# A change to a kernel

A Trainium2 kernel in raw Bass. Each change is traced through the code before it is run; then its result is given, and at the end why.

## The inputs

From the reference program:

~~~python
D_MODEL = 1024
BATCH = 1
SEQ = 1024
DEPTH = 1
GLA_HEADS = 4
GLA_KEY_DIM = D_MODEL // 2
GLA_VALUE_DIM = D_MODEL
GLA_HEAD_K = GLA_KEY_DIM // GLA_HEADS
GLA_HEAD_V = GLA_VALUE_DIM // GLA_HEADS
GATE_RANK = 16
GATE_NORMALIZER = 16.0
CHUNK = 64
POOL_GROUPS = 4
POOL_WIDTH = D_MODEL // 2
POOL_GROUP_W = POOL_WIDTH // POOL_GROUPS
POOL_OUT_GROUP_W = D_MODEL // POOL_GROUPS
POOL_WINDOWS = (2, 4, 8, 16)
N_BRANCHES = 2
D_FF = -(-8 * D_MODEL // (3 * 256)) * 256
IN_WIDTH = 2 * GLA_KEY_DIM + 2 * GLA_VALUE_DIM + 2 * GATE_RANK + POOL_WIDTH + N_BRANCHES * D_MODEL
EPS = 1e-6
ML_HEADS = 4
ML_QK = 64
ML_V = 128
ML_CONV = 4
ML_CHUNK = 64
MLA_HEADS = 8
MLA_NOPE = 64
MLA_ROPE = 32
MLA_V = 64
MLA_Q_RANK = 256
MLA_KV_RANK = 128
ROPE_THETA = 10000.0
Q_BLOCK = 128
D_FF_2 = 4 * D_MODEL
ML_WIDTH = ML_HEADS * ML_V
MLA_WIDTH = MLA_HEADS * MLA_V
MIX_WIDTH = ML_WIDTH + MLA_WIDTH
QK_COLS = 2 * ML_HEADS * ML_QK
GATE_COLS = 2 * ML_HEADS
_drawn_inputs = setup_inputs
def setup_inputs(seed=0):
    out = dict(first_inputs(seed))
    for name, value in second_inputs(seed + 1).items():
        if name != "x":
            out[name + "_2"] = value
    return out
def setup_inputs(seed=0):
    import zlib
    import numpy as np
    out = dict(_drawn_inputs(seed))
    spreads = {}
    factors = {'b_decay_fwd': 3.6,
     'b_decay_bwd': 3.493,
     'conv_b_2': 23.009,
     'q_norm_2': 6.955,
     'kv_norm_2': 4.3,
     'ml_head_norm_2': 8.0}
    for name, (base, spread) in spreads.items():
        noise = np.random.default_rng([zlib.crc32(name.encode()), seed]).standard_normal(out[name].shape)
        drawn = base * np.exp(spread * noise) if base else spread * noise
        out[name] = jnp.asarray(drawn.astype(out[name].dtype))
    for name, factor in factors.items():
        out[name] = (out[name] * factor).astype(out[name].dtype)
    return out
~~~

## The kernel

This version passes the check below. Parts that the changes do not touch are left out, as marked.

~~~python
import itertools
from contextlib import ExitStack
import concourse.bass as bass
from concourse import mybir
ALU = mybir.AluOpType
ACT = mybir.ActivationFunctionType
AX = mybir.AxisListType
F32 = mybir.dt.float32
F32R = mybir.dt.float32r
I32 = mybir.dt.int32
BF16 = mybir.dt.bfloat16
P = 128
D = 1024
T = 1024
KT = D // P
HALF = 512
EPS = 1e-6
GH = 4
# ... lines 19 to 26 left out
VEC = {}
NVEC = 0
for _name, _n in VEC_ROWS:
    VEC[_name] = NVEC
    NVEC += _n
# ... lines 32 to 38 stand in the diff
U_IN2 = U_WO + KT
N_IN2 = 17
U_QKV = U_IN2 + N_IN2
U_WO2 = U_QKV + 16
U_END = U_WO2 + 2 + 2 * (KT - 2)
NORMS = [("mix", 0), ("ffn", 8), ("final", 8), ("mix2", 0), ("post_mix", 8),
         ("post_mix_b", 6), ("mlp", 0), ("post_mlp", 8)]
NORM_AT = {}
SQ_BASE = {}
_b = 0
for _i, (_name, _n) in enumerate(NORMS):
# ... lines 50 to 75 stand in the diff
for _u in range(U_END):
# ... lines 77 to 84 stand in the diff
BANK = (0, 1, 2, 3, 0, 2, 3)
RING = 4
HALF1 = (4, 4, 3)
PAIRS1 = [(c, t) for c in range(3) for t in range(HALF1[c])]
OUT1 = ((5, 6), (7, 0), (1, 2), (3, 4))
# ... lines 90 to 101 left out
AT = {pr: m for m, pr in enumerate(SEQ)}
OUTS_OF_PAIR = ("u2", "u3", "22", "11", "21", "12")
POSTS = [(0, "u2"), (1, "u2")] + [(p, what) for p in range(2) for what in OUTS_OF_PAIR[1:]]
POSTS += [(p, what) for p in range(2, N_PAIR) for what in OUTS_OF_PAIR]
POST_AT = {pw: n for n, pw in enumerate(POSTS)}
# ... lines 107 to 115 left out
    for first, versions, at, free in ((0, (1, 2, 3), [order.index(r) for r in range(7)], 7),
                                      (P2, (4, 5, 6, 7), [5, 1, 2, 0, 4, 3, 6], 7)):
# ... lines 118 to 137 left out
def nth(u):
    return u // 2 + 1
class Step:
    def __init__(self, c, s=0, i=0):
        self.c, self.s, self.i = c, s, i
    def __add__(self, k):
        return Step(self.c + k, self.s, self.i)
    def times(self, m, plus=0):
        v = self.c * m + plus
        return self.i * (self.s * m) + v if self.s else v
    @property
    def par(self):
        return self.c % 2
    def nth(self, plus=0):
        v = self.c // 2 + 1 + plus
        return self.i * (self.s // 2) + v if self.s else v
    def landed(self):
        return self.i * (8 * self.s) + LANDED[self.c] if self.s else LANDED[self.c]
SEMS = ("in_sum in_hi in_lo in_product in_first in_post t_fresh t_gained "
# ... lines 157 to 199 left out
def two_block_kernel(nc, A, out):
# ... lines 201 to 204 left out
    w_in = A["w_in"][0].rearrange("(k p) n -> p k n", p=P)
# ... lines 206 to 215 left out
    proj = dram("proj", (N_PROJ * P, T))
# ... lines 217 to 224 left out
    def tile_of(t, j, n=1):
        return t[j * P:(j + n) * P, :].rearrange("(k p) t -> p k t", p=P)
    with ctx:
        def sb(name, shape, dt=F32, c=ctx):
            return c.enter_context(nc.sbuf_tensor(name, shape, dt))
        S = {n: ctx.enter_context(nc.semaphore(n)) for n in SEMS}
# ... lines 231 to 248 left out
        PS = [ctx.enter_context(nc.psum_tensor(f"ps{i}", [P, T], F32)) for i in range(4)]
        acc = sb("acc", [P, KT, T])
        raw = sb("w_raw", [P, 2, KT * P])
        whi = sb("w_hi_t", [P, 2, KT * P], F32R)
        wlo = sb("w_lo_t", [P, 2, KT * P], F32R)
        stage = sb("stage", [P, 2, T])
        ssq = sb("ssq", [P, T])
        rstd = sb("rstd", [P, T])
        ident = sb("ident", [P, P])
        ones = sb("ones", [P, P])
# ... lines 259 to 272 left out
        with ExitStack() as s:
# ... lines 274 to 288 left out
            with ExitStack() as s2:
                h1hi = sb("h1hi", [P, KT, T], F32R, s2)
                h1lo = sb("h1lo", [P, KT, T], F32R, s2)
# ... lines 292 to 309 left out
        def at(name, shape, kb, dt=F32):
            return nc.alloc_sbuf_tensor_at(name, shape, dt, offset=LEFT + int(kb * KB))
# ... lines 312 to 348 left out
        gq, gk, gv, gr = acc[:, 0, :], acc[:, 1, :], acc[:, 2:4, :], acc[:, 6:8, :]
# ... lines 350 to 352 left out
        def load_unit(sp, u, src, nk=KT, parts=None):
# ... lines 354 to 378 left out
            pool.tensor_tensor(hi, r, ones[:, 0:1].to_broadcast([P, nk * P]), ALU.mult).then_inc(S["w_hi"], 1)
            pool.wait_ge(S["w_hi"], u.times(1, 1))
            pool.tensor_tensor(lo, r, hi.bitcast(F32), ALU.subtract).then_inc(S["w_split"], 1)
# ... lines 382 to 384 left out
        def split_unit(pool, u, nk=KT, pieces=1):
# ... lines 386 to 390 left out
            for s in cuts:
                ins = pool.tensor_tensor(whi[:, u.par, s], raw[:, u.par, s], ones[:, 0:1].to_broadcast([P, n]), ALU.mult)
            ins.then_inc(S["w_hi"], 1)
            pool.wait_ge(S["w_hi"], u.times(1, 1))
            for s in cuts:
                ins = pool.tensor_tensor(wlo[:, u.par, s], raw[:, u.par, s], whi[:, u.par, s].bitcast(F32), ALU.subtract)
            ins.then_inc(S["w_split"], 1)
        def split_hi(act, u):
            act.wait_ge(S["w_landed"][u.par], u.landed())
            act.wait_ge(S["unit_done"], u.times(1, -1))
            act.activation(whi[:, u.par, :], raw[:, u.par, :], ACT.Copy).then_inc(S["w_hi"], 1)
        def split_lo(pool, u):
            pool.wait_ge(S["w_hi"], u.times(1, 1))
            pool.tensor_tensor(wlo[:, u.par, :], raw[:, u.par, :], whi[:, u.par, :].bitcast(F32), ALU.subtract)\
                .then_inc(S["w_split"], 1)
        def mm_unit(pe, u, xhi, xlo, nk=KT, wait_k=None, pair=None, to=None, ks=None, w=None, begin=True, end=True,
                    halves=(0, 1), back=-1):
            pe.wait_ge(S["w_split"], u.times(1, 1))
            if pair is not None:
                pe.wait_ge(S["unit_out"][(u.c - 1) % 2], nth(u.c - 1))
            elif u.c >= 2:
                pe.wait_ge(S["unit_out"][u.par], u.nth(back))
# ... lines 413 to 425 left out
            if end:
                mm.then_inc(S["unit_done"], 1)
# ... lines 428 to 432 left out
        def norm_add(dve, name, k, src=None):
            m = SQ_BASE[name] + k
            sq = stage[:, m % 2, :] if src is None else src
            n = NORM_AT[name]
            dve.wait_ge(S["sq_done"], m + 1)
            if k == 0:
                if n:
                    dve.wait_ge(S["rstd_ready"], n)
                dve.tensor_copy(ssq[:, :], sq).then_inc(S["sq_added"], 1)
            else:
                dve.wait_ge(S["sq_added"], m)
                dve.tensor_tensor(ssq[:, :], ssq[:, :], sq, ALU.add).then_inc(S["sq_added"], 1)
        def sum_tokens(pe, pair, tiles):
            for c in range(C):
                for k, src in enumerate(tiles):
                    mm = pe.matmul(PS[pair][:, c * P:(c + 1) * P], src[:, c * P:(c + 1) * P], ones[:, :],
                                   start=(k == 0), stop=(k == len(tiles) - 1))
            return mm
        def spread_tokens(pe, pair, diagonal):
            for b in range(2):
                mm = pe.matmul(PS[pair][:, b * HALF:(b + 1) * HALF], ones[:, :],
# ... lines 454 to 458 left out
        def norm_sum(pe, name, nk, ps=2):
            pe.wait_ge(S["sq_added"], SQ_BASE[name] + nk)
            sum_tokens(pe, ps, [ssq]).then_inc(S["norm_sum"], 1)
        def norm_spread(pe, name, ps=2):
            pe.wait_ge(S["norm_mean"], 3 * (NORM_AT[name] + 1))
            spread_tokens(pe, ps, ssq).then_inc(S["norm_sum"], 1)
        def norm_mean(dve, name, nk, ps=2):
            n = NORM_AT[name] + 1
            dve.wait_ge(S["norm_sum"], 2 * n - 1)
            dve.tensor_scalar(tok(0), by_tile(PS[ps][:, :])[:, :, 0:1], 1.0 / (nk * P), EPS, ALU.mult, ALU.add)\
# ... lines 469 to 472 left out
            diagonal(dve, ssq[:, :], 0).then_inc(S["norm_mean"], 1)
        def norm_root(act, name, dst, ps=2):
            act.wait_ge(S["norm_sum"], 2 * (NORM_AT[name] + 1))
            act.activation(dst, PS[ps][:, :], ACT.Sqrt).then_inc(S["rstd_ready"], 1)
# ... lines 477 to 480 left out
        def scale_lo(dve, at, k, src, g, hi, lo):
            dve.wait_ge(S["hi_ready"], at + k + 1)
            dve.scalar_tensor_tensor(out=lo[:, k, :], in0=src, scalar=g, in1=hi[:, k, :].bitcast(F32),
                                     op0=ALU.mult, op1=ALU.subtract).then_inc(S["lo_ready"], 1)
        OPERAND = {"mix": 0, "mix2": 12}
        def lo_wait(pe, name):
            return lambda k: pe.wait_ge(S["lo_ready"], OPERAND[name] + k + 1)
        def no_wait(eng, k):
            pass
        def stores_before(u, first, before):
            f = first if first % 2 == u.par else first + 1
            return u.nth(-(f // 2 + 1) + before[u.par])
        def store_dve(dve, u, first, before, pair=None):
            dve.wait_ge(S["unit_done"], u.times(1, 1))
            if not (u.s == 0 and stores_before(u, first, before) == 0):
                v = stores_before(u, first, before)
                dve.wait_ge(S["stored"][u.par], v * 16)
            dve.tensor_tensor(stage[:, u.par, :], PS[u.par if pair is None else pair][:, :], rstd[:, :],
                              ALU.mult).then_inc(S["unit_out"][u.par], 1)
        def store_act(act, u, dst):
# ... lines 501 to 507 stand in the diff
        def all_stored(eng, counts):
            for i in range(2):
                eng.wait_ge(S["stored"][i], counts[i])
        N_CONST = 7
        def start_pool(pool):
            pool.memset(ident[:, :], 0.0).then_inc(S["consts_ready"], 1)
            pool.memset(ones[:, :], 1.0).then_inc(S["consts_ready"], 1)
# ... lines 515 to 552 left out
        def start_act(act):
# ... lines 554 to 564 left out
            act.dma_start(tile_of(x_d, 0, KT), acc[:, :, :]).then_inc(S["x_spilled"], 16)
# ... lines 566 to 572 left out
        w_lr = whi[:, 0, 0:HALF].rearrange("p (k c) -> p k c", k=KT)
# ... lines 574 to 579 left out
        def row_means(dve):
            dve.wait_ge(S["row_squared"], C)
            dve.tensor_scalar(tok(0), tok(0), 1.0 / D, EPS, ALU.mult, ALU.add).then_inc(S["norm_mean"], 1)
            dve.wait_ge(S["norm_mean"], 1)
            dve.reciprocal(tok(0), tok(0)).then_inc(S["norm_mean"], 1)
            dve.wait_ge(S["norm_mean"], 2)
            dve.wait_ge(S["consts_ready"], N_CONST)
            diagonal(dve, ssq[:, :], 0).then_inc(S["norm_mean"], 1)
# ... lines 588 to 594 stand in the diff
              .then_inc(S["lr_landed"], 16)
        def lr_split(pool):
            w = raw_lr.rearrange("p (k c) -> p k c", k=KT)
            pool.wait_ge(S["lr_landed"], 16)
            pool.tensor_tensor(w_lr[:, :, 0:32], w, ones[:, 0:KT].rearrange("p (k c) -> p k c", c=1)
                               .to_broadcast([P, KT, 32]), ALU.mult).then_inc(S["w_hi"], 1)
            pool.wait_ge(S["w_hi"], 1)
            pool.tensor_tensor(w_lr[:, :, 32:64], w, w_lr[:, :, 0:32].bitcast(F32), ALU.subtract)\
                .then_inc(S["w_split"], 1)
        def lr_unit(pe):
            pe.wait_ge(S["w_split"], 1)
            for k in range(KT):
                pe.wait_ge(S["lo_ready"], k + 1)
                for n, x in enumerate((h1hi, h1lo)):
# ... lines 609 to 612 left out
            mm.then_inc(S["unit_done"], 1)
        def first_operands_act(act):
            for k in range(KT):
                act.wait_ge(S["row_squared"], k + 1)
                scale_hi(act, k, acc[:, k, :], col("norm_mix", k), h1hi)
        def first_operands_dve(dve):
            for k in range(KT):
                scale_lo(dve, OPERAND["mix"], k, acc[:, k, :], col("norm_mix", k), h1hi, h1lo)
        T_OF = {3: 0, 1: 1, 2: 2, 5: 3}
        thi, tlo = ophi[:4], oplo[:4]
        t1, t2, t3, t4 = fresh[0], fresh[3], fresh[2], fresh[3]
        def piece(k, j):
            return acc[:, k, j * HALF:(j + 1) * HALF]
# ... lines 626 to 710 stand in the diff
            if r in IN_SUM_OF:
# ... lines 712 to 743 stand in the diff
            p, r = IN_SEQ[m]
            if r == 0 and p >= 2:
                pe.wait_ge(S["in_post"], IN_POST[p - 2, "12"])
            if r == 4:
                pe.wait_ge(S["in_first"], p + 1)
            if r == 5:
# ... lines 750 to 759 stand in the diff
                hi, lo = thi[T_OF[r]], tlo[T_OF[r]]
            else:
                pe.wait_ge(S["lo_ready"], KT)
                hi, lo = [part(t, *{0: (0, 0), 4: (1, 0), 6: (1, 1)}[r]) for t in (h1hi, h1lo)]
            out = in_bank(p, r)
            opens = r in ((0, 1, 2, 3))
            for k in range(4):
                wh, wl = in_ring(whi, m)[:, k * P:(k + 1) * P], in_ring(wlo, m)[:, k * P:(k + 1) * P]
                for i, (w, x) in enumerate(((wh, hi), (wh, lo), (wl, hi))):
                    mm = pe.matmul(out, w, x[:, k, :], start=(opens and k == 0 and i == 0), stop=(k == 3 and i == 2),
                                   skip_group_check=not opens)
# ... lines 771 to 779 stand in the diff
                    pe.wait_ge(S["in_post"], IN_POST[IN_LAST - 1, "12"])
                    decay(pe, 0, 0)
                in_product(pe, m)
        def in_first(act, p):
            act.wait_ge(S["in_product"], IN_AT[p, 0] + 1)
            if p < 2:
                act.wait_ge(S["t_fresh"], p + 1)
# ... lines 787 to 793 stand in the diff
            else:
                act.wait_ge(S["t_fresh"], i + 1)
            act.activation(thi[i][:, :, :], (t1, t2, t3, t4)[i][:, :, :], ACT.Copy).then_inc(S["hi_ready"], 1)
        def t1_gained(act):
            act.wait_ge(S["t_fresh"], 1)
            for k in range(4):
# ... lines 800 to 821 stand in the diff
                if m + 4 < N_IN_SEQ:
                    in_hi(act, m + 4)
        def t1_dve(dve):
            dve.wait_ge(S["w_split"], 1)
            dve.tensor_tensor(t1[:, :, :], part(acc, 0, 1), part(acc, 0, 0), ALU.subtract).then_inc(S["t_fresh"], 1)
        def t2_dve(dve):
            dve.wait_ge(S["t_gained"], 1)
            for k in range(4):
                ins = dve.scalar_tensor_tensor(out=t2[:, k, :], in0=part(acc, 1, 1)[:, k, :],
                                               scalar=col("norm_mix", 4 + k), in1=t1[:, k, :],
                                               op0=ALU.mult, op1=ALU.subtract)
            ins.then_inc(S["t_fresh"], 1)
        def t34_dve(dve, i):
            if i == 0:
                dve.wait_ge(S["t_fresh"], 2)
            else:
                dve.wait_ge(S["lo_ready"], KT + 2)
                dve.wait_ge(S["t_fresh"], 3)
            for k in range(4):
                ins = dve.scalar_tensor_tensor(out=(t3, t4)[i][:, k, :], in0=part(acc, i, 0)[:, k, :],
                                               scalar=col("norm_mix", 4 * i + k), in1=t2[:, k, :],
                                               op0=ALU.mult, op1=ALU.subtract)
            ins.then_inc(S["t_fresh"], 1)
        def t_lo(dve, i):
            dve.wait_ge(S["hi_ready"], KT + i + 1)
            dve.wait_ge(S["t_fresh"], max(2, i + 1))
            dve.tensor_tensor(tlo[i][:, :, :], (t1, t2, t3, t4)[i][:, :, :], thi[i][:, :, :].bitcast(F32),
                              ALU.subtract).then_inc(S["lo_ready"], 1)
        def lr_dve(dve):
            dve.wait_ge(S["unit_done"], U_IN + 1)
            dve.wait_ge(S["rstd_ready"], NORM_AT["mix"] + 1)
            dve.tensor_tensor(lrT, PS[3][0:64, :], rstd[0:64, :], ALU.mult).then_inc(S["unit_out"][0], 1)
# ... lines 854 to 891 stand in the diff
                    gate_min(dve, 0, 0)
                if p == IN_LAST and r == 6:
# ... lines 894 to 907 stand in the diff
        def mid_bank(i):
            return 1 if i == 1 else 0
        def mid_weights(sp, u):
            c0 = REST0 + (u - MID0) * P
            if u < N_IN:
                load_unit(sp, Step(u), w_in[:, :, c0:c0 + P])
            else:
                ya_wo_unit(sp, u - N_IN)
# ... lines 916 to 922 left out
        def scan_mask(dve):
            dve.wait_ge(S["cols_ready"], 1)
            dve.wait_ge(S["x_spilled"], 16)
            dve.wait_ge(S["in_post"], IN_POST[IN_LAST, "22"])
# ... lines 927 to 930 left out
        def gate_min(dve, h, d):
            n = 2 * h + d
            dve.wait_ge(S["z_log"], 3 * n + 1)
            if n == 0:
                dve.wait_ge(S["in_product"], IN_AT[IN_LAST, 5] + 1)
# ... lines 936 to 958 left out
        def gla_sp(sp):
            def qkv(h):
                sp.wait_ge(S["qk_weighted"], 8 * h)
                sp.dma_start(gq, proj[h * P:(h + 1) * P, :]).then_inc(S["qk_loaded"], 16)
                sp.dma_start(gk, proj[(4 + h) * P:(5 + h) * P, :]).then_inc(S["qk_loaded"], 16)
                sp.wait_ge(S["vt_ready"], 2 * h)
                sp.dma_start(gv, tile_of(proj, 8 + 2 * h, 2)).then_inc(S["v_loaded"], 16)
            def gate(h):
                if h:
                    sp.wait_ge(S["o_gate"], 4 * h)
                sp.dma_start(gr, tile_of(proj, 16 + 2 * h, 2)).then_inc(S["r_loaded"], 16)
            for i in range(2):
                sp.wait_ge(S["stored"][i], IN_STORED)
            gate(0)
            for h in range(GH):
                for i in range(MIDS):
                    u = Step(MID0 + MIDS * h + i)
                    if h == GH - 1 and i == MIDS - 1:
                        sp.wait_ge(S["o_lo"], 1)
                        sp.dma_start(ub, proj[25 * P:26 * P, :]).then_inc(S["u_loaded"], 16)
                    sp.wait_ge(S["unit_out"][u.par], u.nth())
                    sp.dma_start(proj[(MID_ROW + u.c) * P:(MID_ROW + u.c + 1) * P, :], stage[:, u.par, :])\
                      .then_inc(S["stored"][u.par], 16)
                    mid_weights(sp, u.c + 2)
                    if i == 2 and h < GH - 1:
                        qkv(h + 1)
                    if i == 2 and h == GH - 1:
                        sp.wait_ge(S["qk_weighted"], 8 * GH)
                        sp.wait_ge(S["vt_ready"], 2 * GH)
                        sp.wait_ge(S["o_stored"], 32 * (GH - 1))
                        for k in range(6):
                            sp.dma_start(oback[k], o_d[k * P:(k + 1) * P, :]).then_inc(S["o_back"][k // 5], 16)
                if h < GH - 1:
                    gate(h + 1)
# ... lines 993 to 999 stand in the diff
        def wup_sp(sp):
            sp.wait_ge(S["wup_zero"], 1)
            for r in (0, 32):
                sp.dma_start(wup[r:r + 16, 0, :], A["w_decay_up_fwd"][0]).then_inc(S["gla_loaded"], 16)
                sp.dma_start(wup[r + 16:r + 32, 1, :], A["w_decay_up_bwd"][0]).then_inc(S["gla_loaded"], 16)
        def gla_pe(pe):
# ... lines 1006 to 1011 left out
            def turn_v(h):
                pe.wait_ge(S["v_loaded"], 16 * (h + 1))
                pe.wait_ge(S["in_post"], IN_POST[IN_LAST, "12"])
                if h:
                    pe.wait_ge(S["o_gate"], 4 * h - 1)
                for half in range(2):
# ... lines 1018 to 1022 left out
                    for c in range(4):
                        for e in range(2):
                            tr = pe.transpose(PS[2 + half][:, c * 256 + e * P:c * 256 + (e + 1) * P],
                                              gv[:, e, (4 * half + c) * P:(4 * half + c + 1) * P], ident[:, :])
                    tr.then_inc(S["vt_ready"], 1)
            def scores(h, d):
# ... lines 1029 to 1032 left out
                if d == 1:
                    u = Step(MID0 + MIDS * h + 1)
                    pe.wait_ge(S["unit_out"][u.par], u.nth())
# ... lines 1036 to 1048 left out
            def keys_values(h, d):
                pe.wait_ge(S["kdtok_ready"], 2 * h + d + 1)
                for i, c in enumerate(order(d)[:C - 1]):
# ... lines 1052 to 1056 left out
            def output(h):
# ... lines 1058 to 1060 left out
                for e in range(2):
                    for c in range(C):
# ... lines 1063 to 1068 left out
                        for i, (w, x) in enumerate(terms):
# ... lines 1070 to 1080 left out
            def mid_unit(h, i, amid=None):
# ... lines 1082 to 1085 left out
                elif i != 2:
                    v = Step(u.c - 1)
                    pe.wait_ge(S["unit_out"][v.par], v.nth())
                mm_unit(pe, u, h1hi, h1lo, to=PS[mid_bank(i)], wait_k=amid)
# ... lines 1090 to 1186 left out
        def gla_dve(dve):
# ... lines 1188 to 1190 left out
            for h in range(GH):
                for d in range(2):
# ... lines 1193 to 1242 left out
                    for i in range(C - 1):
# ... lines 1244 to 1248 left out
                        if i == 0:
                            ins = dve.tensor_copy(St[:, d, od[1], :], kv)
                        else:
                            dve.wait_ge(S["state_step"], (C - 1) * n + i)
                            ins = dve.scalar_tensor_tensor(
# ... lines 1254 to 1362 left out
        def merge_dve(dve):
# ... lines 1364 to 1370 left out
            def pool(g):
# ... lines 1372 to 1389 left out
                for n, (t, count) in enumerate(edges):
                    ins = dve.scalar_tensor_tensor(out=pooled[:, t:t + 1], in0=pooled[:, t:t + 1],
# ... lines 1392 to 1404 left out
                dve.tensor_tensor(a, ya_bank(j)[:, :], a, ALU.mult).then_inc(S["unit_out"][u.par], 1)
# ... lines 1406 to 1882 left out
            act.dma_start(tile_of(x2_d, 0, KT), acc[:, :, :]).then_inc(S["x_spilled"], 16)
# ... lines 1884 to 2233 left out
                dve.tensor_tensor(x4[RO, 1, :], q[SW, :], ROT[SW, :], ALU.mult).then_inc(S["unit_out"][uq.par], 1)
# ... lines 2235 to 2479 left out
        def states(dve, a):
            dve.wait_ge(*count("qw_exp", a + 1))
            for i in range(NU):
                m = a * NU + i
                dve.wait_ge(*count("u_made", min(3 * (m // 3) + 3, 2 * NU)))
                if i == 0:
                    ins = dve.tensor_copy(state[a][:, 0, :], u_place(m))
                else:
                    dve.wait_ge(S["c_made"], m)
                    t = (i + 1) * P - 1
                    ins = dve.scalar_tensor_tensor(out=state[a][:, i, :], in0=state[a][:, i - 1, :],
# ... lines 2491 to 2497 left out
        def roots(dve, h):
# ... lines 2499 to 2503 left out
            for step in range(HS):
                if step not in (0, 3):
                    dve.wait_ge(S["h_step"], HS * h + step)
                if step == 0:
                    ins = dve.scalar_tensor_tensor(out=v, in0=den, scalar=-1.0, in1=em, op0=ALU.mult, op1=ALU.max)
                if step == 1:
                    ins = dve.tensor_tensor(v, den, v, ALU.max)
                if step == 2:
                    ins = dve.scalar_tensor_tensor(out=v, in0=v, scalar=EPS, in1=v, op0=ALU.mult, op1=ALU.mult)
                if step == 3:
                    dve.wait_ge(*count("h_squared", h + 1))
                    ins = dve.tensor_reduce(ss, hsq[h % 2], AX.X, ALU.add)
                if step == 4:
                    ins = dve.scalar_tensor_tensor(out=v, in0=ss, scalar=1.0 / P, in1=v, op0=ALU.mult, op1=ALU.add)
                if step == 5:
                    ins = dve.reciprocal(v, v)
# ... lines 2520 to 2610 left out
        def numerators(pe, h):
# ... lines 2612 to 2614 left out
            for i, blocks in enumerate(BY_BANK):
                piece = 3 * h + i
# ... lines 2617 to 2650 left out
        HT = (slice(0, HALF), slice(HALF, T))
# ... lines 2652 to 2820 left out
        def wo2_dve(dve):
# ... lines 2822 to 2866 left out
            def sum34(i, k):
                dve.wait_ge(*count2("t_made", 8))
                if i == 0:
                    ins = dve.tensor_tensor(t_of(2, k), first_block[:, k, :], t_of(1, k), ALU.subtract)
                else:
                    ins = dve.scalar_tensor_tensor(out=t_of(5, k), in0=acc[:, 4 + k, HT[0]], scalar=col(G3, 4 + k),
# ... lines 2873 to 2959 left out
        def weight_sums(pool, p, which):
            t, n = raw_of(p), kh(p)
            a11, a12, a21, a22 = [t[:, i, k:k + n, :].rearrange("p k c -> p (k c)") for i in (0, 1) for k in (0, n)]
            s1, s2, s3 = [w[:, 0:n * P] for w in wsums(p)]
# ... lines 2964 to 3078 left out
        def product(pe, m):
# ... lines 3080 to 3092 left out
            for k in range(n):
                wh, wl = wshi[ring(m)][:, k * P:(k + 1) * P], wslo[ring(m)][:, k * P:(k + 1) * P]
# ... lines 3095 to 3200 left out
        def mix(dve, h, n0, steps):
# ... lines 3202 to 3463 left out
        def end_adds(dve, p):
            for i in range(2):
# ... lines 3466 to 3468 left out
                if m == POST:
                    ins = dve.tensor_copy(ssqe[:, :], sqe[:, m % 2, :])
                else:
                    ins = dve.tensor_tensor(ssqe[:, :], ssqe[:, :], sqe[:, m % 2, :], ALU.add)
# ... lines 3473 to 3699 left out
~~~

## The check

Each version is built for the chip and then run in the instruction-level simulator with its race detector on. The run must end, and the outputs must be finite and agree with the reference within bounds. A version can fail by a data race, a semaphore race, a deadlock, NaN or inf, wrong values, a read of memory that it has not written, or a refusal by the build. The simulator fills memory that was never written with NaN and refuses most reads of bytes that still belong to an earlier tile.

## Change 1, to the kernel above

~~~diff
--- before.py
+++ after.py
@@ -32,7 +32,7 @@
 F1 = D_FF // P
 F2 = D_FF2 // P
 U_IN = 0
-N_IN = 21
+N_IN = 23
 N_PROJ = 45
 U_YA = U_IN + N_IN
 U_WO = U_YA + KT
@@ -50,26 +50,22 @@
     NORM_AT[_name] = _i
     SQ_BASE[_name] = _b
     _b += _n
-IN_PAIRS = [t for h in range(GH) for t in ((h, 4 + h), (8 + 2 * h, 9 + 2 * h), (16 + 2 * h, 17 + 2 * h))]
+IN_ALL = [t for h in range(GH) for t in ((h, 4 + h), (8 + 2 * h, 9 + 2 * h), (16 + 2 * h, 17 + 2 * h))]
+IN_SINGLE, IN_PAIRS = IN_ALL[0], IN_ALL[1:]
 N_INP = len(IN_PAIRS)
 IN_LAST = N_INP - 1
 IN_ORDER = (0, 1, 2, 3, 4, 5, 6)
-IN_FIRST = (0, 4, 3, 1, 2, 5, 6)
 IN_END = (0, 1, 2, 3, 5, 4, 6)
-IN_SEQ = [(p, r) for r in IN_FIRST for p in range(2)] + [(p, r) for p in range(2, N_INP)
-                                                            for r in (IN_END if p == IN_LAST else IN_ORDER)]
+IN_SEQ = [(p, r) for p in range(N_INP) for r in (IN_END if p == IN_LAST else IN_ORDER)]
 IN_AT = {pr: m for m, pr in enumerate(IN_SEQ)}
 N_IN_SEQ = len(IN_SEQ)
 IN_OUTS = ("22", "11", "21", "12")
 def in_posts(p, r):
-    if p < 2:
-        return {1: ("u2",), 2: ("u3", "22", "22s", "11"), 5: ("21", "21s"), 6: ("12", "12s")}.get(r, ())
     return {1: ("u2",), 2: ("u3",), 3: ("22", "22s"), 4: ("11",), 5: ("21", "21s"), 6: ("12", "12s")}.get(r, ())
 IN_POST = {pw: n + 1 for n, pw in enumerate((p, what) for p, r in IN_SEQ for what in in_posts(p, r))}
-IN_SUM = {pw: n + 1 for n, pw in enumerate([(p, w) for w in (1, 2, 3, 4) for p in range(2)] +
-                                           [(p, w) for p in range(2, N_INP) for w in (1, 3, 2, 4)])}
+IN_SUM = {pw: n + 1 for n, pw in enumerate((p, w) for p in range(N_INP) for w in (1, 3, 2, 4))}
 IN_SUM_OF = {3: 1, 1: 2, 2: 3, 6: 4}
-IN_STORED = 64 * (N_INP // 2)
+IN_STORED = 64 * ((N_INP + 1) // 2)
 THREE = {U_IN2 + 4} | {U_QKV + 2 * h for h in range(0, 8, 2)}
 LANDED = []
 _c = [0, 0]
@@ -77,8 +73,8 @@
     if _u != U_IN and not (U_QKV <= _u < U_WO2 and (_u - U_QKV) % 4 >= 2):
         _c[_u % 2] += 48 if _u in THREE else 16
     LANDED.append(_c[_u % 2])
-    if _u == U_IN:
-        _c = [_n + 32 * (len(IN_PAIRS) // 2) for _n in _c]
+    if _u == U_IN + 2:
+        _c = [_c[0] + 32 * (N_INP // 2), _c[1] + 32 * ((N_INP + 1) // 2)]
 ORDER = (0, 1, 2, 3, 4, 5, 6)
 FIRST = (0, 4, 6, 1, 3, 2, 5)
 PARTED = (6, 1, 2, 3, 5)
@@ -501,7 +497,7 @@
             act.wait_ge(S["unit_out"][u.par], u.nth())
             act.dma_start(dst, stage[:, u.par, :]).then_inc(S["stored"][u.par], 16)
         BEFORE_MIDS = (IN_STORED // 16, IN_STORED // 16)
-        B2 = tuple(n + (N_IN - 1) // 2 for n in BEFORE_MIDS)
+        B2 = tuple(n + (N_IN - 3) // 2 for n in BEFORE_MIDS)
         ALL_IN = tuple(16 * n for n in B2)
         N0_IN2 = sum((U_IN2 + j) % 2 == 0 for j in range(N_IN2))
         ALL_IN2 = (ALL_IN[0] + 16 * N0_IN2, ALL_IN[1] + 16 * (N_IN2 - N0_IN2))
@@ -588,7 +584,7 @@
         def row_spread(pe):
             pe.wait_ge(S["norm_mean"], 3)
             for b in range(2):
-                pe.matmul(PS[1][:, b * HALF:(b + 1) * HALF], ones[:, :], ssq[:, b * HALF:(b + 1) * HALF],
+                pe.matmul(PS[2][:, b * HALF:(b + 1) * HALF], ones[:, :], ssq[:, b * HALF:(b + 1) * HALF],
                           start=True, stop=True).then_inc(S["norm_sum"], 1)
         def lr_load(sp):
             sp.dma_start(raw_lr.rearrange("p (k c) -> p k c", k=KT), w_in[:, :, LR0:LR0 + 32])\
@@ -626,85 +622,137 @@
         in_firsts = [piece(0, 1), piece(4, 1)]
         in_u2 = [piece(0, 0), piece(5, 0)]
         in_u3 = piece(4, 0)
-        in_sums = [(piece(2, 1), piece(3, 1), piece(5, 1)), (piece(1, 1), piece(6, 1), piece(7, 1))]
+        in_s1, in_s2, in_s3 = piece(2, 1), piece(3, 1), piece(5, 1)
         in_out = [dict(zip(IN_OUTS, (piece(2, 0), piece(3, 0), piece(1, 0), piece(1, 1)))),
                   dict(zip(IN_OUTS, (piece(6, 0), piece(7, 0), piece(7, 1), piece(6, 1))))]
         in_raw = [raw[:, :, :].rearrange("p i (k c) -> p i k c", k=KT),
                   stage[:, :, :].rearrange("p i (k c) -> p i k c", k=KT)]
+        w_end = [at("w_hi_end", [P, HALF], 8, F32R), at("w_lo_end", [P, HALF], 12, F32R)]
+        def side(p):
+            return (p + 1) % 2
         def in_bank(p, r):
-            return PS[2 * (p % 2) + (r in (1, 2, 5))][:, (r in (2, 5, 3, 6)) * HALF:(r in (2, 5, 3, 6)) * HALF + HALF]
+            return PS[2 * side(p) + (r in (1, 2, 5))][:, (r in (2, 5, 3, 6)) * HALF:(r in (2, 5, 3, 6)) * HALF + HALF]
         def in_ring(t, m):
+            if m == N_IN_SEQ - 1:
+                return w_end[t is wlo][:, :]
             return t[:, 1 - m % 4 // 2, m % 2 * HALF:m % 2 * HALF + HALF]
         def in_landed(p):
-            return S["w_landed"][p % 2], 32 * (p // 2 + 1)
+            return S["w_landed"][side(p)], 16 + 32 * (p // 2 + 1)
         def in_blocks(p):
-            t = in_raw[p % 2]
+            t = in_raw[side(p)]
             return [t[:, i, k:k + 4, :].rearrange("p k c -> p (k c)") for i in (0, 1) for k in (0, 4)]
-        def in_sums_of(p):
-            return in_sums[p if p < 2 else 0]
         def in_block(p, r):
             a11, a12, a21, a22 = in_blocks(p)
-            s1, s2, s3 = in_sums_of(p)
-            return (a11, s2, s3, s1, a12, a22, s2)[r]
+            return (a11, in_s2, in_s3, in_s1, a12, a22, in_s2)[r]
+        def in_single_load(sp, i):
+            u = Step(U_IN + 1 + i)
+            c = IN_SINGLE[i]
+            sp.dma_start(raw[:, i, :].rearrange("p (k c) -> p k c", k=KT), w_in[:, :, c * P:(c + 1) * P])\
+              .then_inc(S["w_landed"][u.par], 16)
+        def in_single_hi(act, i):
+            u = Step(U_IN + 1 + i)
+            act.wait_ge(S["w_landed"][u.par], LANDED[u.c] if i == 0 else 16)
+            act.wait_ge(S["w_split"], u.c)
+            if i:
+                act.wait_ge(S["unit_done"], U_IN + 1)
+            act.activation(whi[:, u.par, :], raw[:, i, :], ACT.Copy).then_inc(S["w_hi"], 1)
+        def in_single_lo(dve, i):
+            u = Step(U_IN + 1 + i)
+            dve.wait_ge(S["w_hi"], u.c + 1)
+            dve.tensor_tensor(wlo[:, u.par, :], raw[:, i, :], whi[:, u.par, :].bitcast(F32), ALU.subtract)\
+               .then_inc(S["w_split"], 1)
+        def in_single(pe, i):
+            u = Step(U_IN + 1 + i)
+            pe.wait_ge(S["w_split"], u.c + 1)
+            pe.wait_ge(S["lo_ready"], KT)
+            for k in range(KT):
+                if (i, k) == (0, 3):
+                    row_spread(pe)
+                wh, wl = [t[:, u.par, k * P:(k + 1) * P] for t in (whi, wlo)]
+                for n, (w, x) in enumerate(((wh, h1hi), (wh, h1lo), (wl, h1hi))):
+                    for b in range(2):
+                        mm = pe.matmul(PS[i][:, b * HALF:(b + 1) * HALF], w, x[:, k, b * HALF:(b + 1) * HALF],
+                                       start=(k == 0 and n == 0), stop=(k == KT - 1 and n == 2))
+            mm.then_inc(S["unit_done"], 1)
+        def in_single_out(dve, i):
+            u = Step(U_IN + 1 + i)
+            dve.wait_ge(S["unit_done"], u.c + 1)
+            dve.wait_ge(S["rstd_ready"], NORM_AT["mix"] + 1)
+            dve.wait_ge(S["t_fresh"], 3)
+            dve.wait_ge(S["x_spilled"], 16)
+            for b in range(2):
+                ins = dve.tensor_tensor(in_out[0][IN_OUTS[2 * i + b]], PS[i][:, b * HALF:(b + 1) * HALF],
+                                        rstd[:, b * HALF:(b + 1) * HALF], ALU.mult)
+            ins.then_inc(S["unit_out"][u.par], 1)
+        def in_single_store(sp, i):
+            u = Step(U_IN + 1 + i)
+            sp.wait_ge(S["unit_out"][u.par], u.nth())
+            for b in range(2):
+                sp.dma_start(proj[IN_SINGLE[i] * P:(IN_SINGLE[i] + 1) * P, b * HALF:(b + 1) * HALF],
+                             in_out[0][IN_OUTS[2 * i + b]]).then_inc(S["stored"][0], 16)
         def in_pair_load(sp, p):
-            if p >= 2:
+            if p < 2:
+                sp.wait_ge(S["w_split"], U_IN + 2 + p)
+            else:
                 sp.wait_ge(S["in_lo"], IN_AT[p - 2, 6] + 1)
             for i, c in enumerate(IN_PAIRS[p]):
-                sp.dma_start(in_raw[p % 2][:, i, :, :], w_in[:, :, c * P:(c + 1) * P]).then_inc(S["w_landed"][p % 2], 16)
+                sp.dma_start(in_raw[side(p)][:, i, :, :], w_in[:, :, c * P:(c + 1) * P])\
+                  .then_inc(S["w_landed"][side(p)], 16)
         def in_store(sp, p, what):
             sp.wait_ge(S["in_post"], IN_POST[p, what if what == "11" else what + "s"])
             i, j = int(what[0]) - 1, int(what[1]) - 1
             c = IN_PAIRS[p][i]
-            sp.dma_start(proj[c * P:(c + 1) * P, j * HALF:(j + 1) * HALF], in_out[p % 2][what])\
-              .then_inc(S["stored"][p % 2], 16)
+            sp.dma_start(proj[c * P:(c + 1) * P, j * HALF:(j + 1) * HALF], in_out[side(p)][what])\
+              .then_inc(S["stored"][side(p)], 16)
         def in_sp(sp):
             lr_load(sp)
+            in_single_load(sp, 0)
+            in_single_load(sp, 1)
             in_pair_load(sp, 0)
             in_pair_load(sp, 1)
+            in_single_store(sp, 0)
+            in_single_store(sp, 1)
             for p in range(N_INP):
                 if p + 2 < N_INP:
                     in_pair_load(sp, p + 2)
                 in_store(sp, p, "22")
-                if p == IN_LAST:
-                    sp.wait_ge(S["in_lo"], N_IN_SEQ)
-                    sp.dma_start(gv, tile_of(proj, 8, 2)).then_inc(S["v_loaded"], 16)
-                in_store(sp, p, "11")
+                outs = ("21", "11", "12") if p == IN_LAST else ("11", "21", "12")
+                in_store(sp, p, outs[0])
                 if p == IN_LAST - 1:
                     sp.wait_ge(S["in_lo"], IN_AT[p, 6] + 1)
                     sp.wait_ge(*in_landed(IN_LAST))
                     for u in (MID0, MID0 + 1):
                         mid_weights(sp, u)
-                in_store(sp, p, "21")
-                in_store(sp, p, "12")
+                in_store(sp, p, outs[1])
+                in_store(sp, p, outs[2])
                 if p == IN_LAST - 1:
                     sp.wait_ge(S["stored"][0], IN_STORED)
                     sp.dma_start(gq, proj[0:P, :]).then_inc(S["qk_loaded"], 16)
                     sp.dma_start(gk, proj[4 * P:5 * P, :]).then_inc(S["qk_loaded"], 16)
+            sp.wait_ge(S["in_product"], N_IN_SEQ)
+            sp.dma_start(gv, tile_of(proj, 8, 2)).then_inc(S["v_loaded"], 16)
         def in_sum(pool, p, which):
             a11, a12, a21, a22 = in_blocks(p)
-            s1, s2, s3 = in_sums_of(p)
             if which == 1:
                 pool.wait_ge(*in_landed(p))
-                if p >= 2:
-                    pool.wait_ge(S["in_lo"], IN_AT[p - 1 if p > 2 else 0, 3] + 1)
-                pool.tensor_tensor(s1, a21, a22, ALU.add).then_inc(S["in_sum"], 1)
+                if p:
+                    pool.wait_ge(S["in_lo"], IN_AT[p - 1, 3] + 1)
+                pool.tensor_tensor(in_s1, a21, a22, ALU.add).then_inc(S["in_sum"], 1)
             elif which == 2:
                 pool.wait_ge(S["in_sum"], IN_SUM[p, 1])
-                if p == 1:
-                    pool.wait_ge(S["t_fresh"], 2)
-                if p >= 2:
-                    pool.wait_ge(S["in_lo"], IN_AT[p - 1 if p > 2 else 0, 6] + 1)
-                pool.tensor_tensor(s2, s1, a11, ALU.subtract).then_inc(S["in_sum"], 1)
+                if p:
+                    pool.wait_ge(S["in_lo"], IN_AT[p - 1, 6] + 1)
+                pool.tensor_tensor(in_s2, in_s1, a11, ALU.subtract).then_inc(S["in_sum"], 1)
             elif which == 3:
                 if p == 0:
                     pool.wait_ge(S["t_fresh"], 2)
-                if p >= 2:
-                    pool.wait_ge(S["in_lo"], IN_AT[p - 1 if p > 2 else 0, 2] + 1)
-                pool.tensor_tensor(s3, a21, a11, ALU.subtract).then_inc(S["in_sum"], 1)
+                else:
+                    pool.wait_ge(S["in_lo"], IN_AT[p - 1, 2] + 1)
+                pool.tensor_tensor(in_s3, a21, a11, ALU.subtract).then_inc(S["in_sum"], 1)
             else:
                 pool.wait_ge(S["in_sum"], IN_SUM[p, 2])
                 pool.wait_ge(S["in_lo"], IN_AT[p, 1] + 1)
-                pool.tensor_tensor(s2, a12, s2, ALU.subtract).then_inc(S["in_sum"], 1)
+                pool.tensor_tensor(in_s2, a12, in_s2, ALU.subtract).then_inc(S["in_sum"], 1)
         def in_hi(act, m):
             p, r = IN_SEQ[m]
             act.wait_ge(*in_landed(p))
@@ -712,32 +760,20 @@
                 act.wait_ge(S["in_sum"], IN_SUM[p, IN_SUM_OF[r]])
             if m >= 4:
                 act.wait_ge(S["in_product"], m - 3)
-            elif m >= 2:
-                act.wait_ge(S["unit_done"], U_IN + 1)
+            else:
+                act.wait_ge(S["unit_done"], U_IN + 2 + m // 2)
+            if m == N_IN_SEQ - 1:
+                act.wait_ge(S["stored"][0], IN_STORED)
             act.activation(in_ring(whi, m), in_block(p, r), ACT.Copy).then_inc(S["in_hi"], 1)
-        POOL_LOW = (2, 3, 5, 6, 7, 8, 9)
         def in_lo(eng, m):
             eng.wait_ge(S["in_hi"], m + 1)
-            if m and (m in POOL_LOW) != (m - 1 in POOL_LOW):
-                eng.wait_ge(S["in_lo"], m)
             eng.tensor_tensor(in_ring(wlo, m), in_block(*IN_SEQ[m]), in_ring(whi, m).bitcast(F32), ALU.subtract)\
                .then_inc(S["in_lo"], 1)
         def in_pool(pool):
             lr_split(pool)
-            in_lo(pool, 2)
-            in_lo(pool, 3)
             pool.wait_ge(S["x_spilled"], 16)
             pool.wait_ge(S["t_fresh"], 1)
-            for which in (1, 2, 3):
-                for p in range(2):
-                    in_sum(pool, p, which)
-            for m in (5, 6, 7):
-                in_lo(pool, m)
-            for p in range(2):
-                in_sum(pool, p, 4)
-            in_lo(pool, 8)
-            in_lo(pool, 9)
-            for p in range(2, N_INP):
+            for p in range(N_INP):
                 for which in (1, 3, 2, 4):
                     in_sum(pool, p, which)
         def in_product(pe, m):
@@ -750,10 +786,11 @@
                 pe.wait_ge(S["in_post"], IN_POST[p, "u3"])
             if r == 6:
                 pe.wait_ge(S["in_post"], IN_POST[p, "22"])
-            if (p, r) == (0, 1):
+            if m == 0:
                 pe.wait_ge(S["rstd_ready"], NORM_AT["mix"] + 1)
-            if (p, r) == (1, 1):
                 pe.wait_ge(S["unit_out"][0], 1)
+            if (p, r) == (1, 0):
+                pe.wait_ge(S["unit_out"][0], 2)
             pe.wait_ge(S["in_lo"], m + 1)
             if r in T_OF:
                 pe.wait_ge(S["lo_ready"], KT + T_OF[r] + 1)
@@ -771,9 +808,9 @@
             mm.then_inc(S["in_product"], 1)
         def in_pe(pe):
             lr_unit(pe)
+            in_single(pe, 0)
+            in_single(pe, 1)
             for m in range(N_IN_SEQ):
-                if m == 2:
-                    row_spread(pe)
                 if m == IN_AT[IN_LAST, 3]:
                     pe.wait_ge(S["gla_loaded"], 64)
                     pe.wait_ge(S["unit_out"][0], 1)
@@ -787,7 +824,7 @@
                 act.wait_ge(S["x_spilled"], 16)
             else:
                 act.wait_ge(S["in_post"], IN_POST[p - 2, "u2"])
-            act.activation(in_firsts[p % 2], in_bank(p, 0), ACT.Copy).then_inc(S["in_first"], 1)
+            act.activation(in_firsts[side(p)], in_bank(p, 0), ACT.Copy).then_inc(S["in_first"], 1)
         def t_hi(act, i):
             if i == 0:
                 act.wait_ge(S["t_gained"], 1)
@@ -800,22 +837,19 @@
                 ins = act.activation(t1[:, k, :], t1[:, k, :], ACT.Copy, scale=col("norm_mix", k))
             ins.then_inc(S["t_gained"], 1)
         def in_act(act):
-            for m in range(4):
-                in_hi(act, m)
+            in_single_hi(act, 0)
             t1_gained(act)
-            in_first(act, 0)
             t_hi(act, 0)
-            in_first(act, 1)
-            in_hi(act, 4)
+            in_single_hi(act, 1)
+            norm_root(act, "mix", rstd[:, :])
             t_hi(act, 1)
-            for m in (5, 6, 7):
-                in_hi(act, m)
-            norm_root(act, "mix", rstd[:, :], ps=1)
             t_hi(act, 2)
-            in_hi(act, 8)
-            in_hi(act, 9)
+            in_hi(act, 0)
             t_hi(act, 3)
-            for m in range(6, N_IN_SEQ):
+            in_hi(act, 1)
+            in_hi(act, 2)
+            in_hi(act, 3)
+            for m in range(N_IN_SEQ):
                 p, r = IN_SEQ[m]
                 if r == 0:
                     in_first(act, p)
@@ -854,38 +888,43 @@
         def in_post(dve, p, what):
             r = {"u2": 1, "u3": 2, "22": 3, "11": 4, "21": 5, "12": 6}.get(what)
             if r is None:
-                t, j = in_out[p % 2][what[:2]], int(what[1]) - 1
+                t, j = in_out[side(p)][what[:2]], int(what[1]) - 1
                 dve.wait_ge(S["in_post"], IN_POST[p, what[:2]])
                 ins = dve.tensor_tensor(t, t, rstd[:, j * HALF:(j + 1) * HALF], ALU.mult)
             else:
                 dve.wait_ge(S["in_product"], IN_AT[p, r] + 1)
-                if what in IN_OUTS and p >= 2:
-                    dve.wait_ge(S["stored"][p % 2], 64 * (p // 2))
+                if what in IN_OUTS and p:
+                    dve.wait_ge(S["stored"][side(p)], 64 * ((p + 1) // 2))
                 if what == "u2":
                     dve.wait_ge(S["in_first"], p + 1)
-                    ins = dve.tensor_tensor(in_u2[p % 2], in_bank(p, 1), in_firsts[p % 2], ALU.add)
+                    ins = dve.tensor_tensor(in_u2[side(p)], in_bank(p, 1), in_firsts[side(p)], ALU.add)
                 elif what == "11":
-                    ins = dve.tensor_tensor(in_out[p % 2]["11"], in_bank(p, 4), rstd[:, 0:HALF], ALU.mult)
+                    ins = dve.tensor_tensor(in_out[side(p)]["11"], in_bank(p, 4), rstd[:, 0:HALF], ALU.mult)
                 else:
                     dve.wait_ge(S["in_post"], IN_POST[p, "u3" if what == "22" else "u2"])
-                    out = in_u3 if what == "u3" else in_out[p % 2][what]
-                    ins = dve.tensor_tensor(out, in_bank(p, r), in_u3 if what == "22" else in_u2[p % 2], ALU.add)
+                    out = in_u3 if what == "u3" else in_out[side(p)][what]
+                    ins = dve.tensor_tensor(out, in_bank(p, r), in_u3 if what == "22" else in_u2[side(p)], ALU.add)
             ins.then_inc(S["in_post"], 1)
         def in_dve(dve):
-            in_lo(dve, 0)
-            in_lo(dve, 1)
+            in_single_lo(dve, 0)
             t1_dve(dve)
             row_means(dve)
             t2_dve(dve)
             t_lo(dve, 0)
-            in_lo(dve, 4)
+            in_single_lo(dve, 1)
             t34_dve(dve, 0)
             t_lo(dve, 1)
             lr_dve(dve)
+            in_single_out(dve, 0)
             t34_dve(dve, 1)
             t_lo(dve, 2)
+            in_lo(dve, 0)
             t_lo(dve, 3)
-            for m in range(6, N_IN_SEQ):
+            in_lo(dve, 1)
+            in_single_out(dve, 1)
+            in_lo(dve, 2)
+            in_lo(dve, 3)
+            for m in range(N_IN_SEQ):
                 p, r = IN_SEQ[m]
                 if p == IN_LAST and r == 4:
                     scan_mask(dve)
@@ -894,14 +933,14 @@
                     gate_scan(dve, 0, 0)
                 for what in in_posts(p, r):
                     in_post(dve, p, what)
-                if m + 4 < N_IN_SEQ and m + 4 not in POOL_LOW:
+                if m + 4 < N_IN_SEQ:
                     in_lo(dve, m + 4)
         NORM16 = 1.0 / 16.0
         QSCALE = float(P) ** -0.5
         MID, END = (63, 64), (P - 1, 0)
         Ering = [lt[:, :], mn[:, :]]
-        MID0 = 1
-        MID_ROW = 24
+        MID0 = 3
+        MID_ROW = 22
         MIDS = (N_IN - MID0) // GH
         def order(d):
             return list(range(C)) if d == 0 else list(range(C - 1, -1, -1))
@@ -993,7 +1032,7 @@
         def mid_pool(pool):
             for u in range(MID0, N_IN):
                 if u < MID0 + 2:
-                    pool.wait_ge(S["in_product"], N_IN_SEQ - 2 if u == MID0 else N_IN_SEQ)
+                    pool.wait_ge(S["in_product"], N_IN_SEQ - 3 if u == MID0 else N_IN_SEQ)
                 split_unit(pool, Step(u))
         def wup_pool(pool):
             pool.memset(wup[:, :, :], 0.0).then_inc(S["wup_zero"], 1)
~~~

### Trace

1. Hunks in order.
   - `N_IN` 21→23. The first (q,k) pair becomes two single units 1 and 2, and `N_INP` becomes 11.
   - `IN_SEQ` is plain order, 77 long. The `in_posts`, `IN_SUM`, `IN_STORED` and `LANDED` formulas change.
   - `B2` uses `N_IN - 3`. `row_spread` moves to `PS[2]`.
   - The big hunk adds `side(p)`, `w_end`, the `in_single_*` functions, one set of sums, and new load and store gates.
   - `in_lo` runs only on DVE. The bank gates of `in_product`, and the orders of `in_pe`, `in_act` and `in_dve`, are new.
   - `in_post` indexes by `side`. `MID0` is 3, `MID_ROW` is 22, and the `mid_pool` gate is minus 3.

2. Do the unit counters line up?
   - `w_hi`, `w_split` and `unit_done` take 1 from the lr unit, 2 from single 0 and 3 from single 1, so mid unit 3 is the fourth on each.
   - `unit_out[0]` gets lr (1) and unit 2 (2). `unit_out[1]` gets unit 1 (1). Unit 3 then gives 2 = `nth(3)`.
   - `MIDS` = (23-3)//4 = 5 as before, and `MID_ROW + 3` = 25, the old first row. `U_YA` stays odd.

3. `w_landed`.
   - Single 0 adds 16 to [1] and single 1 adds 16 to [0].
   - Pair 0 is on side 1 and waits 16+32 = 48. Pair 1 (side 0) waits 48, pair 2 waits 80, pair 10 waits 208.
   - `LANDED` after unit 2 becomes [176, 208], which is five and six pairs, so unit 3 expects 224.
   - Could pair 0 satisfy single 0's wait for 16? `sp.wait_ge(S["w_split"], U_IN + 2 + p)` holds pair 0 until `w_split` is 2, after ACT passed that wait. Pair 1 waits for 3, which also frees `raw`.

4. `stored`.
   - Side 0 gets four single stores (64) and pairs 1,3,5,7,9 (320), total 384. Side 1 gets six pairs, 384. `IN_STORED` is 64*6.
   - `64 * ((p + 1) // 2)` gives p=1: 64 (the singles), p=2: 64 (pair 0), p=9: 320, p=10: 320. Each equals every earlier store on that side.
   - `B2` adds ten mids per side, as before.

5. Weight slots. Single 0 uses slot 1 and single 1 uses slot 0.
   - lr's `w_lr` lies in slot 0; `in_single_hi(1)` waits for `unit_done` 1.
   - `in_hi` for m=0,1 (slot 1) waits for `unit_done` 2, and for m=2,3 (slot 0) waits for 3. Later m waits for product m-4.
   - At the end, m=72,73 are slot 1 and m=74,75 slot 0; m=76 would be slot 1 again but goes to `w_end`. Unit 3 (slot 1) waits for 77-3 = 74 products, so 73 is done. Unit 4 waits for 77.

6. `w_end` at 8 and 12 KB past `LEFT`: whose bytes? The definition of `LEFT` is left out.
   - Ahead of it stands `act.wait_ge(S["stored"][0], IN_STORED)`, and the `gv` load moved behind `sp.wait_ge(S["in_product"], N_IN_SEQ)`.
   - Offsets 8 and 12 in `acc` would be `piece(2,0)` and `piece(3,0)`, the side-0 outputs "22" and "11", inside `gv`. On that reading both waits fit exactly.
   - Can the wait hang? It needs pair 9's stores, which need product 69. ACT reaches `in_hi(76)` at trip 72, so products up to 75 have their weights. SP's mid loads before pair 9's last stores need only `in_lo` 70, landed 208 and whatever `load_unit` waits for (partly left out). It advances.

7. PSUM.
   - Singles 0 and 1 fill `PS[0]` and `PS[1]`, whole; `lo_ready` at KT comes first, so x is through its first scaling.
   - `row_spread` uses `PS[2]` and `norm_root` now reads its default, 2. Lr remains in `PS[3]`.
   - Pair 0 is on banks 2/3: m=0 waits for `rstd_ready` (`PS[2]` read) and `unit_out[0]` 1 (`PS[3]` read).
   - Pair 1 is on 0/1: (1,0) waits for `unit_out[0]` 2, from single 1's output. Single 0's output is earlier on DVE, a strict FIFO by the Trainium skill's ScalarE/VectorE/GpSimdE queue statement, in "PSUM — Partial Sum Buffer".
   - Pair 2 waits for pair 0's "12". Decay runs while pair 10 holds banks 2/3, the same side as the old last pair.

8. First overwrites of `acc`.
   - `in_first(0)` now writes `piece(4,1)`, which `t2_dve` reads (if `part` cuts quarters), yet its wait is only `t_fresh` 1. Is that a race? It also waits for product 1, and product 0 waits for `unit_out[0]` 1 from `lr_dve`, which DVE issues after `t34_dve(0)` waited for `t_fresh` 2. Ordered.
   - u2 of pair 0 writes `piece(5,0)`, which `t34_dve(1)` reads (`t_fresh` 4). Product 1 needs `in_lo` 2, hence `in_hi` 2, which ACT issues after `t_hi(3)` waited for `t_fresh` 4. Ordered.
   - `in_single_out` overwrites `piece(2,0)`, `(3,0)`, `(1,0)`, `(1,1)`, with waits for `t_fresh` 3 and `x_spilled` 16: after t1 and t3.
   - `in_s3` at `piece(5,1)` waits for `t_fresh` 2; `in_s1` and `in_s2` lie in t1's quarter and follow `t_fresh` 1.

9. Sums with one buffer set. Trip p=1: sum 1 waits for `in_lo` of (0,3), sum 3 for (0,2), sum 2 for (0,6), sum 4 for own (1,1). Each is the last reader of the bytes replaced. The removed `POOL_LOW` handoff has no remaining user, since all `in_lo` are on DVE.

10. Startup order as a deadlock test.
   - ACT: single hi 0, t1 gain, t_hi 0, single hi 1 (`w_split` 2, `unit_done` 1), `norm_root` (`norm_sum` 2), t_hi 1, t_hi 2, in_hi 0, t_hi 3, in_hi 1..3.
   - DVE: single lo 0, t1, means, t2, t_lo 0, single lo 1, t3, t_lo 1, lr, out 0, t4, t_lo 2, in_lo 0, t_lo 3, in_lo 1, out 1.
   - PE single 0 pauses at k=3 for `norm_mean` 3, which DVE reaches without `rstd`. ACT's root follows, then t_hi 1 releases t_lo 1. `in_hi(1)` needs sum 2, which Pool can reach after `t_fresh` 2. No cycle.

11. Steady state. DVE at trip m has issued `in_lo` to m+3; `in_hi(m+4)` needs product m. SP loads pair 3 on `in_lo` 14, given at trip 9, before trip 10 waits for the single stores, already queued. The last pair's "21" is stored before "11", matching `IN_END`.

12. Reloads. `gq` and `gk` reuse `acc[:,0]` and `acc[:,1]` after `stored[0]` 384, when side 0 is finished; pair 10 uses side-1 pieces. `gv` reads rows 8,9 (pair 0), whose stores pair 2's outputs awaited.

13. Operands: single products are 512 columns, one bank each; `w_end` is F32R, written by ACT and DVE as `whi` and `wlo` are. `t is wlo` picks index 1. Legal.

14. Weighing: no fault was found. The riskiest access is `w_end`, closed by `act.wait_ge(S["stored"][0], IN_STORED)` if `LEFT` is the base of `acc`, which the printed lines suggest but do not show. The forecast is a pass.

Verdict before the run: it passes the check (chance of passing: 82 in 100).

### Result

The version passed the check. It also gave the right result on a Trainium2 chip.

## Why change 1 passed

A near version failed with a data race:

~~~text
RaceCondition: Single-core race (core 0)
WRITE(acc) without proper synchronization with prior op READ(acc) that updates x_spilled to 16, but this WRITE only waited on x_spilled >= 0. The prior op is SDMA packets on HWDGE queue of Activation (qActDynamicHW) engines 0,1,2,3,4,5,6,7,8,9,10,11,12,13,14,15 (#0 on engine 0).
Prior Instruction I-2895 : ACT DMACopy wait:S[xt_ev]>=16 out=[dt.float32@x_feature_major_set:[[1024, 128], [131072, 8], [1, 1024]]] in=[dt.float32@acc_set:[[8192, 128], [1024, 8], [1, 1024]]] queue=qActDynamicHW mode=Copy oob_is_err=True cce_op=AluOpType.bypass single_packet=False ant_dge_precooked=True  update:S[x_spilled]+=16
[cut]
~~~

From that version to this one:

~~~diff
--- before.py
+++ after.py
@@ -680,4 +680,5 @@
             dve.wait_ge(S["rstd_ready"], NORM_AT["mix"] + 1)
             dve.wait_ge(S["t_fresh"], 3)
+            dve.wait_ge(S["x_spilled"], 16)
             for b in range(2):
                 ins = dve.tensor_tensor(in_out[0][IN_OUTS[2 * i + b]], PS[i][:, b * HALF:(b + 1) * HALF],
~~~

The easiest place to break is the first write into `acc`. `start_act` spills all of it with `act.dma_start(tile_of(x_d, 0, KT), acc[:, :, :]).then_inc(S["x_spilled"], 16)`, and `in_single_out(dve, 0)` then overwrites `piece(2, 0)` and `piece(3, 0)`. `dve.wait_ge(S["x_spilled"], 16)` keeps this right.

The near version lacks only that line. Its message names a `WRITE(acc)` against the ACT copy's `READ(acc)` and says the write "only waited on x_spilled >= 0". The writing instruction is cut off; likely it is unit 1's `tensor_tensor`.

The other waits there do not imply the spill has ended. `unit_done` and `t_fresh` concern other work. `rstd_ready` comes from ACT after it issued the DMA, and the DMA page makes only the full increment of 16 mean landed. That rule decides the case, and the message agrees.

Unit 2's output is ordered even so: it follows `in_lo(dve, 1)`, which needs an `in_sum` that Pool issues after `pool.wait_ge(S["x_spilled"], 16)`.

In the kernel before the change, the first writes into `acc` came behind the `x_spilled` waits in `in_first` and `in_pool`. `in_single_out` adds an earlier writer that depends on neither. The near version on a chip: not run.

The trace in hindsight. The forecast was right. Step 8 decides it: it lists the waits "for `t_fresh` 3 and `x_spilled` 16" ahead of the overwritten pieces. It credits them only with "after t1 and t3" and never says that the spill DMA reads these bytes, so the place the near version broke was closed without being named. Step 14 ranked `w_end` as the riskiest access instead.

Recounted: 77 products, `LANDED` [176, 208], `stored` at 384 per side, and 74 products before unit 3 all hold.

Step 6 rested on `LEFT`, left out, and said so; step 8 guessed how `part` cuts. The pass removes the doubt about `w_end` for the checker, and the correct chip run agrees.

To carry over. When a change adds an earlier writer to a buffer that a DMA is still reading out, check that this writer itself, or something it depends on, waits for the DMA's full completion count; a semaphore from the issuing engine's later compute does not show it.
